# A change to a kernel

A Trainium2 kernel in Tile for eight cores. Each change is traced through the code before it is run; then its result is given, and at the end why.

## The inputs

From the reference program:

~~~python
D_MODEL = 2048
BATCH = 1
SEQ = 256
DEPTH = 1
N_META = 16
GRID_W = 64
C_HY = 1024
HY_ORDER = 2
HY_EMB = 33
HY_HID = 64
SHORT_K = 3
C_FN = 1024
FN_GROUPS = 4
C_NA = 1024
NA_HEADS = 16
NA_HEAD_DIM = C_NA // NA_HEADS
NA_KH_MAX = 8
NA_KW = 16
NA_QB = 16
NA_KU = 32
N_BRANCH = 3
EPS = 1e-6
NEG_INF = -1e30
SPLIT_SIZES = ((HY_ORDER + 1) * C_HY, C_HY, C_FN, C_FN, 3 * C_NA, C_NA, N_BRANCH * D_MODEL)
N_IN = sum(SPLIT_SIZES)
kernel_name = 'hybrid_hyena_fnet_natten_encoder'
_drawn_inputs = setup_float32
def setup_float32(seed: int = 0) -> dict:
    key = jax.random.key(0)
    ks = jax.random.split(key, 24)
    def nrm(k, shape, std):
        return std * jax.random.normal(k, shape, jnp.float32)
    L = SEQ + N_META
    decay0 = jnp.linspace(math.log(1e-2) / 1.5, math.log(1e-2) / 0.3, C_HY, dtype=jnp.float32)
    return {
        'x': nrm(ks[0], (BATCH, SEQ, D_MODEL), 1.0),
        'meta_tokens': nrm(ks[1], (N_META, D_MODEL), 1.0),
        'norm_g': 1.0 + nrm(ks[2], (DEPTH, D_MODEL), 0.02),
        'w_in': nrm(ks[3], (DEPTH, D_MODEL, N_IN), D_MODEL ** -0.5),
        'hy_conv_w': nrm(ks[4], (DEPTH, SHORT_K, (HY_ORDER + 1) * C_HY), SHORT_K ** -0.5),
        'hy_conv_b': nrm(ks[5], (DEPTH, (HY_ORDER + 1) * C_HY), 0.02),
        'hy_flt_w1': nrm(ks[6], (DEPTH, HY_EMB, HY_HID), HY_EMB ** -0.5),
        'hy_flt_b1': nrm(ks[7], (DEPTH, HY_HID), 0.1),
        'hy_flt_w2': nrm(ks[8], (DEPTH, HY_HID, HY_HID), HY_HID ** -0.5),
        'hy_flt_b2': nrm(ks[9], (DEPTH, HY_HID), 0.1),
        'hy_flt_w3': nrm(ks[10], (DEPTH, HY_HID, HY_HID), HY_HID ** -0.5),
        'hy_flt_b3': nrm(ks[11], (DEPTH, HY_HID), 0.1),
        'hy_flt_w4': nrm(ks[12], (DEPTH, HY_HID, HY_ORDER * 2 * C_HY), 0.5 * L ** -0.5),
        'hy_flt_freq': 1.0 + nrm(ks[13], (DEPTH, HY_HID), 0.1),
        'hy_decay': jnp.broadcast_to(decay0, (DEPTH, HY_ORDER, 2, C_HY)) + nrm(ks[14], (DEPTH, HY_ORDER, 2, C_HY), 0.1),
        'hy_skip': nrm(ks[15], (DEPTH, HY_ORDER, C_HY), 0.5),
        'na_rpb': nrm(ks[16], (DEPTH, NA_HEADS, 2 * NA_KH_MAX - 1, 2 * NA_KW - 1), 0.1),
        'na_meta_bias': nrm(ks[17], (DEPTH, NA_HEADS, N_META), 0.1),
        'w_branch_a': nrm(ks[18], (DEPTH, C_HY, D_MODEL), C_HY ** -0.5),
        'w_branch_b': nrm(ks[19], (DEPTH, C_FN, D_MODEL), C_FN ** -0.5),
        'w_branch_c': nrm(ks[20], (DEPTH, C_NA, D_MODEL), C_NA ** -0.5),
        'w_out': nrm(ks[21], (DEPTH, D_MODEL, D_MODEL), D_MODEL ** -0.5),
        'final_g': 1.0 + nrm(ks[22], (D_MODEL,), 0.02),
    }
def setup_float32(seed=0):
    import zlib
    import numpy as np
    out = dict(_drawn_inputs(seed))
    spreads = {}
    factors = {'norm_g': 4.802,
     'hy_conv_b': 3.776,
     'na_rpb': 50.936,
     'na_meta_bias': 173.157,
     'final_g': 22.656}
    for name, (base, spread) in spreads.items():
        noise = np.random.default_rng([zlib.crc32(name.encode()), seed]).standard_normal(out[name].shape)
        drawn = base * np.exp(spread * noise) if base else spread * noise
        out[name] = jnp.asarray(drawn.astype(out[name].dtype))
    for name, factor in factors.items():
        out[name] = (out[name] * factor).astype(out[name].dtype)
    return out
def setup_inputs():
    return {k: jnp.asarray(v).astype(jnp.bfloat16) for k, v in setup_float32(0).items()}
~~~

## The kernel

This version passes the check below. Parts that the changes do not touch are left out, as marked.

~~~python
import math
import ml_dtypes
import numpy as np
from concourse import bass, mybir
from concourse.replica_groups import get_cc_xor_peer_info
BF = mybir.dt.bfloat16
F32 = mybir.dt.float32
ACT = mybir.ActivationFunctionType
ALU = mybir.AluOpType
AX = mybir.AxisListType
L = 272
NM = 16
P = 128
ALL = ("core_a", "core_b", "hbm")
def input_shard_spec():
    return {
        "hy_decay": (None, None, None, ALL),
        "hy_skip": (None, None, ALL),
        "na_rpb": (None, ALL, None, None),
        "na_meta_bias": (None, ALL, None),
        "w_branch_a": (None, None, ALL),
        "w_branch_b": (None, None, ALL),
        "w_branch_c": (None, None, ALL),
        "w_out": (None, None, ALL),
        "final_g": (ALL,),
    }
def _bf(a):
    return np.ascontiguousarray(a.astype(np.float32).astype(ml_dtypes.bfloat16))
def _constants():
# ... lines 30 to 60 left out
    def main(m):
        n = m.shape[2]
        return _bf(m[:256].reshape(2, 128, 2, n).transpose(1, 0, 2, 3).reshape(128, 4, n))
    def main2(m):
        return _bf(m[:256].reshape(2, 128, -1).transpose(1, 0, 2))
    def block(parts, rows):
        out = np.zeros((rows, parts[0][1].shape[1]))
        for at, m in parts:
            out[at:at + m.shape[0]] = m
        return _bf(out)
# ... lines 71 to 78 left out
    early = np.concatenate([np.concatenate([negt, np.zeros((128, 1), f32)], 1).view(ml_dtypes.bfloat16),
                            _bf(np.eye(128)), _bf(mask), _bf(flip)], axis=1)
    feat = _bf(fpad)
    return dict(three, chm=_bf(chm), early=np.ascontiguousarray(early).view(f32), feat=feat)
def kernel(tc, ins, outs):
    nc = tc.nc
    C = {k: nc.inline_tensor(v, name="cst_" + k) for k, v in _constants().items()}
    pid = nc.sync.partition_id()
    pidp = nc.gpsimd.partition_id()
    out = outs[0]
    win = ins["w_in"].rearrange("o (k p) n -> p (o k) n", p=128)
    groups = [list(range(8))]
    E = mybir.EngineType
    with (
        tc.sbuf_pool(name="sb", bufs=1) as sb,
        tc.sbuf_pool(name="wk", bufs=2) as wk,
        tc.psum_pool(name="pz", bufs=3) as pz,
        tc.psum_pool(name="pt", bufs=2) as pt,
        tc.psum_pool(name="pm", bufs=3) as pm,
        tc.manual_schedule(engines={E.SP, E.Pool, E.PE}),
    ):
        def T(shape, name, dt=BF, tag=None):
            return sb.tile(list(shape), dt, name=name, tag=tag or name)
        mm = nc.tensor.matmul
        x2 = T((128, 2, 2048), "xtok")
        nc.sync.dma_start(out=x2[:, 0, :], in_=ins["x"][0, 0:128, :])
        early = T((128, 164), "early", F32)
        nc.scalar.dma_start(out=early[:], in_=C["early"][:, :])
        gx = T((128, 128), "gx")
        nc.vector.memset(gx[:], 0.0)
        nc.scalar.dma_start(out=gx[0:16, :], in_=bass.AP(ins["norm_g"], 0, [[128, 16], [1, 128]]))
        nc.scalar.dma_start(out=x2[:, 1, :], in_=ins["x"][0, 128:256, :])
        negt = early[:, 0:3]
        ident = early[:].bitcast(BF)[:, 8:136]
        mask = early[:].bitcast(BF)[:, 136:200]
        flip = early[:].bitcast(BF)[:, 200:328]
        feat = T((128, L), "feat")
        feats = feat[0:33, :]
        zt = T((128, 256), "zt")
        nc.vector.memset(zt[:], 0.0)
        xm = T((128, 2048), "xm")
        nc.vector.memset(xm[:], 0.0)
        sm = T((128, 128), "sm")
        nc.vector.memset(sm[:], 0.0)
        wz = {}
        def loadw(key, col, n):
            if key not in wz:
                wz[key] = T((128, 16, n), "wz_" + key, tag="xtok" if key == "mb" else None)
            nc.sync.dma_start(out=wz[key][:], in_=win[:, :, bass.ds(col, n)])
        wz["ma"] = T((128, 16, 256), "wz_ma")
        for a, b in ((0, 4), (4, 8), (8, 16)):
            nc.sync.dma_start(out=wz["ma"][:, a:b, :], in_=win[:, a:b, bass.ds(pid * 256 + 10240, 256)])
        nc.sync.dma_start(out=feat[:], in_=C["feat"][:, :])
        nc.sync.dma_start(out=xm[0:16, :], in_=ins["meta_tokens"][:, :])
        loadw("mc", pid * 256 + 10240 + 4096, 256)
        w2 = T((64, 64), "w2")
        nc.sync.dma_start(out=w2[:], in_=ins["hy_flt_w2"][0, :, :])
        w3 = T((64, 64), "w3")
        nc.sync.dma_start(out=w3[:], in_=ins["hy_flt_w3"][0, :, :])
        loadw("u", pid * 128, 128)
        xT = T((128, 16, L), "xT")
        xTs = T((128, 16, L), "xTs")
        ys = {b: T((128, 256), "ys_" + b) for b in "abc"}
        yg = {b: T((128, 8, 256), "yg_" + b) for b in "abc"}
        ms = [[T((128, 128), "ms%d%d" % (m, t)) for t in range(2)] for m in range(2)]
        mg = [[T((128, 8, 128), "mg%d%d" % (m, t)) for t in range(2)] for m in range(2)]
        fT = [T((128, 384), "fT%d" % i) for i in range(2)]
# ... lines 146 to 149 left out
        with tc.collective(replica_groups=groups, shared_outs=recvs, sems=12) as cc:
            def gather(dst, src, i):
                inc = cc.remote_dma_broadcast_einops(dst, src, remote_sem=cc.sems[i], repeat="R p f -> S p R f")
                cc.wait_inc(cc.sems[i], inc, acquire=[dst])
            w1 = T((33, 64), "w1")
            nc.gpsimd.dma_start(out=w1[:], in_=ins["hy_flt_w1"][0, :, :])
            for i, n in enumerate(("hy_flt_b1", "hy_flt_b2", "hy_flt_b3", "hy_flt_freq")):
                nc.gpsimd.dma_start(out=sm[i:1 + i, 0:64], in_=ins[n][:, :])
            fwd = T((128, 3, 896), "fwd")
            inv = T((128, 2, 2, 384), "inv")
            invr = T((128, 384), "invr")
            seqm = T((128, 2, 2, 256), "seqm")
            seqr = T((128, 256), "seqr")
            Ar = T((128, 128), "Ar")
            mhalf = T((128, 2), "mhalf", F32)
            nc.vector.memset(mhalf[:], -0.5)
            ones = T((128, 128), "ones")
            nc.vector.memset(ones[:], 1.0)
            ssq = T((128, 5), "ssq", F32)
            nc.vector.memset(ssq[:], 1.0)
            sin0 = T((128, 1), "sin0")
            nc.scalar.activation(sin0[:], mhalf[:, 0:1], ACT.Sin)
            pwarm = pt.tile([128, 256], F32, name="pwarm", tag="tp")
            def warm(n):
                for _ in range(n):
                    mm(pwarm[:], zt[:, 0:128], zt[:], start=True, stop=True)
            junk = xTs[:].rearrange("p k t -> p (k t)")
            msq = T((128, 3), "msq", F32)
            rst = T((128, 3), "rst", F32)
            rB = T((128, L), "rB")
            gT = T((128, 16), "gT", F32)
            with tc.manual_schedule(engines={E.DVE, E.Activation}):
                warm(15)
                pgx = pt.tile([128, 128], BF, name="pgx", tag="tp")
                nc.scalar.activation(junk[:, 1024:2048], x2[:, 0, 1024:2048], ACT.Square, accum_out=ssq[:, 1:2])
                for t in range(2):
                    for h in range(2):
                        p = pm.tile([128, 8, 128], BF, name="ptx", tag="mx")
                        for i in range(8):
                            nc.tensor.transpose(p[:, i, :], x2[:, t, (8 * h + i) * 128:(8 * h + i + 1) * 128], ident)
                            if (t, h, i) == (0, 0, 3):
                                nc.tensor.transpose(pgx[:], gx[:], ident)
                                nc.vector.tensor_copy(gT[:], pgx[:, 0:16])
                        lo = 16 + 128 * t
                        if h == 0:
                            for q in range(0, 8, 8 - 4 * t):
                                e = q + 8 - 4 * t
                                nc.vector.tensor_tensor(
                                    xT[:, q:e, lo:lo + 128], p[:, q:e, :],
                                    gT[:, q:e].unsqueeze(2).broadcast_to([128, e - q, 128]), ALU.mult)
                        else:
                            for i in range(8):
                                nc.scalar.activation(xT[:, 8 + i, lo:lo + 128], p[:, i, :], ACT.Copy, scale=gT[:, 8 + i:9 + i])
                nc.vector.scalar_tensor_tensor(
                    junk[:, 0:1024], x2[:, 0, 0:1024], 1.0, x2[:, 0, 0:1024], ALU.mult, ALU.mult, accum_out=ssq[:, 0:1])
                nc.vector.scalar_tensor_tensor(
                    junk[:, 2048:3328], x2[:, 1, 0:1280], 1.0, x2[:, 1, 0:1280], ALU.mult, ALU.mult, accum_out=ssq[:, 2:3])
                nc.scalar.activation(junk[:, 3328:4096], x2[:, 1, 1280:2048], ACT.Square, accum_out=ssq[:, 3:4])
                MAGIC = 12582912.0
                sins = []
                us_ = {}
                def sine_in(i, w, h_in):
                    ph = pm.tile([64, L], F32, name="ph", tag="mx")
                    mm(ph[:], w[:], h_in, start=True, stop=True)
                    u_ = T((64, L), "mlp_u%d" % i, F32, tag="mlp_u")
                    nc.scalar.activation(u_[:], ph[:], ACT.Identity, bias=fqb[:, i:1 + i], scale=fq[:])
                    us_[i] = u_
                def sine_mod(i):
                    u_ = us_[i]
                    r_ = T((64, L), "mlp_r%d" % i, F32, tag="mlp_r")
                    nc.vector.tensor_scalar(r_[:], u_[:], MAGIC, MAGIC, ALU.add, ALU.subtract)
                    nc.vector.tensor_tensor(u_[:], u_[:], r_[:], ALU.subtract)
                def sine_out(i, h_out):
                    sins.append(nc.scalar.activation(h_out, us_[i][:], ACT.Sin, scale=6.2831845))
                hh = [wk.tile([64, L], BF, name="mlp_h") for _ in range(2)]
                xres = T((128, 2, 256), "xres")
                nc.gpsimd.tensor_copy(xres[:], x2[:, :, bass.ds(pidp * 256, 256)])
                nc.gpsimd.memset(fwd[:, 0:2, 560:896], 0.0)
                nc.gpsimd.memset(fwd[:, 2, :], 0.0)
                h3 = T((64, 384), "h3")
                nc.gpsimd.memset(h3[:, 272:384], 0.0)
                nc.gpsimd.memset(inv[:, :, :, 272:384], 0.0)
                nc.gpsimd.memset(invr[:, 272:384], 0.0)
                nc.gpsimd.memset(seqr[:], 0.0)
                nc.gpsimd.memset(Ar[:], 0.0)
                pads = {}
                for n in ("upad", "x1pad", "vT"):
                    pads[n] = T((128, 384), n)
                    nc.gpsimd.memset(pads[n][:, 272:384], 0.0)
                qz = T((128, 2, 256), "qz")
                nc.gpsimd.memset(qz[:], 0.0)
                Vz = T((128, 2, 3, 128), "Vz")
                nc.gpsimd.memset(Vz[:], 0.0)
                pes = T((128, 4, 384), "pes")
                nc.gpsimd.memset(pes[:, :, 272:384], 0.0)
                for i in range(2):
                    nc.gpsimd.memset(fT[i][:, 272 + 32 * i:384], 0.0)
                cv = T((12, 128), "cv")
                nc.sync.dma_start(
                    out=cv[0:9, :],
                    in_=ins["hy_conv_w"].rearrange("o t (b c) -> (o t b) c", c=1024)[:, bass.ds(pid * 128, 128)])
                nc.sync.dma_start(
                    out=cv[9:12, :],
                    in_=ins["hy_conv_b"].rearrange("o (b c) -> (o b) c", c=1024)[:, bass.ds(pid * 128, 128)])
                loadw("x1", pid * 128 + 1024, 128)
                w4 = T((64, 4, 128), "w4")
                nc.sync.dma_start(
                    out=w4[:],
                    in_=ins["hy_flt_w4"].rearrange("o h (q c) -> (o h) q c", c=1024)[:, :, bass.ds(pid * 128, 128)])
                dec = T((128, 512), "dec")
                nc.sync.dma_start(
                    out=dec[:], in_=ins["hy_decay"].rearrange("a o d c -> a (o d c)")[0, :].partition_broadcast(128))
                skip = T((1, 256), "skip")
                nc.sync.dma_start(out=skip[:], in_=ins["hy_skip"].rearrange("a o c -> a (o c)"))
                loadw("fn", pid * 128 + 4096, 128)
                nc.sync.dma_start(out=fwd[:, 0:2, 0:560], in_=C["fwd"][:, :, :])
                nc.sync.dma_start(out=fwd[0:16, 2, 0:560], in_=C["fwd_t"][:, :])
                loadw("x2", pid * 128 + 2048, 128)
                nc.sync.dma_start(out=inv[:, :, :, 0:L].rearrange("p k c j -> p (k c) j"), in_=C["inv"][:, :, :])
                nc.sync.dma_start(out=invr[:, 0:L], in_=C["inv_r"][:, :])
                loadw("hg", pid * 128 + 3072, 128)
                loadw("q", pid * 128 + 6144, 128)
                loadw("k", pid * 128 + 7168, 128)
                rpt = T((128, 2, 256), "rpt")
                for h in range(2):
                    for lo in range(2):
                        nc.sync.dma_start(
                            out=rpt[64 * lo:64 * lo + 64, h, :],
                            in_=bass.AP(ins["na_rpb"], h * 465 + (5 - lo) * 31 - 48, [[1, 64], [1, 256]]))
                mbt = T((128, 2, 16), "mbt")
                nc.sync.dma_start(
                    out=mbt[:].rearrange("p h m -> p (h m)"),
                    in_=ins["na_meta_bias"].rearrange("a h m -> a (h m)")[0, :].partition_broadcast(128))
                loadw("v", pid * 128 + 8192, 128)
                loadw("ng", pid * 128 + 9216, 128)
                nc.sync.dma_start(out=seqm[:].rearrange("p k c j -> p (k c) j"), in_=C["seqm"][:, :, :])
                nc.sync.dma_start(out=seqr[0:64, :], in_=C["seqm_r"][:, :])
                chm = T((128, 2, 256), "chm")
                nc.sync.dma_start(out=chm[:], in_=C["chm"].rearrange("h (k p) n -> h p k n", p=128)[bass.ds(pid % 2, 1), :, :, :].rearrange("h p k n -> (h p) k n"))
                loadw("fg", pid * 128 + 5120, 128)
                loadw("mb", pid * 256 + 10240 + 2048, 256)
                wac = T((128, 16, 256), "wb_ac", tag="xT")
                wb = {"a": wac[:, 0:8], "c": wac[:, 8:16], "b": T((128, 8, 256), "wb_b", tag="xm")}
                for b in "acb":
                    nc.sync.dma_start(out=wb[b][:, :, :], in_=ins["w_branch_" + b].rearrange("o (k p) n -> p (o k) n", p=128))
                def zhalf(p, key, c0, lo, h, src=xTs):
                    for i in range(8 * h, 8 * h + 8):
                        mm(p[:, lo:L], wz[key][:, i, c0:c0 + 128], src[:, i, lo:L], start=(i == 0), stop=(i == 15))
                def zproj(key, c0=0, lo=0, between=None):
                    p = pz.tile([128, L], F32, name="pzt", tag="z")
                    zhalf(p, key, c0, lo, 0)
                    if between:
                        between()
                    zhalf(p, key, c0, lo, 1)
                    return p
                tg = {}
                def gate(p, b, m):
                    t = T((128, 256), "tg_%s%d" % (b, m))
                    nc.scalar.activation(t[:], p[:, 16:L], ACT.Tanh, scale=0.5)
                    tg[b, m] = t
                def merge_gate(b, m, between=None):
                    gate(zproj("m" + b, m * 128, 16, between), b, m)
                def short_conv(p, b, o, lo):
                    cw = lambda t: cvT[:, 3 * t + b:1 + 3 * t + b]
                    acc = wk.tile([128, L], F32, name="cacc")
                    nc.scalar.activation(acc[:, lo:L], p[:, lo:L], ACT.Identity, bias=cvT[:, 9 + b:10 + b], scale=cw(1))
                    a = max(lo, 1)
                    nc.vector.scalar_tensor_tensor(acc[:, a:L], p[:, a - 1:L - 1], cw(0), acc[:, a:L], ALU.mult, ALU.add)
                    nc.vector.scalar_tensor_tensor(o[:, lo:L - 1], p[:, lo + 1:L], cw(2), acc[:, lo:L - 1], ALU.mult, ALU.add)
                    nc.vector.tensor_copy(o[:, L - 1:L], acc[:, L - 1:L])
                def gate2(p, name):
                    th = wk.tile([128, 256], F32, name="gth")
                    nc.scalar.activation(th[:], p[:, 16:L], ACT.Tanh, scale=0.5)
                    g = T((128, 256), name)
                    nc.vector.scalar_tensor_tensor(g[:], th[:], 1.0, p[:, 16:L], ALU.add, ALU.mult)
                    return g
                def to_tok(src, name):
                    p = pt.tile([128, 3, 128], BF, name="ptt", tag="tp")
                    for k in range(3):
                        nc.tensor.transpose(p[:, k, :], src[:, k * 128:(k + 1) * 128], ident)
                    t = T((128, 3, 128), name)
                    nc.scalar.activation(t[:], p[:], ACT.Copy)
                    return t
                def spectrum(v, o):
                    V = wk.tile([128, 2, 384], BF, name="Vs")
                    for c, cols in ((0, (0, 128, 512)), (1, (256, 384))):
                        pv = pm.tile([128, 3, 128], F32, name="pv", tag="mx")
# ... lines 337 to 339 left out
                        n = 128 * len(cols)
                        nc.scalar.activation(V[:, c, 0:n], pv[:].rearrange("p a b -> p (a b)")[:, 0:n], ACT.Copy)
                    t1 = wk.tile([128, 2, 256], BF, name="sp1")
                    t2 = wk.tile([128, 2, 256], BF, name="sp2")
                    kr = Kf[:, 0, o, :, :].rearrange("p a b -> p (a b)").unsqueeze(1).broadcast_to([128, 2, 256])
                    ki = Kf[:, 1, o, :, :].rearrange("p a b -> p (a b)").unsqueeze(1).broadcast_to([128, 2, 256])
                    nc.vector.tensor_tensor(t1[:], V[:, :, 0:256], kr, ALU.mult)
                    nc.vector.tensor_tensor(t2[:], V[:, :, 0:256], ki, ALU.mult)
                    R = wk.tile([128, 5, 128], BF, name="spR")
                    Rf = R[:].rearrange("p a b -> p (a b)")
                    nc.vector.tensor_tensor(Rf[:, 0:256], t1[:, 0, :], t2[:, 1, :], ALU.add)
                    nc.vector.tensor_tensor(Rf[:, 256:512], t1[:, 1, :], t2[:, 0, :], ALU.subtract)
                    nc.vector.tensor_tensor(Rf[:, 512:640], V[:, 0, 256:384], Kr[:, o, :], ALU.mult)
                    return R
                pe_ = {}
                zs = {}
                def early_gate(b, m, h):
                    if h == 0:
                        pe_[b, m] = pz.tile([128, L], F32, name="pzt", tag="z")
                    zhalf(pe_[b, m], "m" + b, m * 128, 16, h, xT)
                def rescale(b, m):
                    zs[b, m] = T((128, 256), "zs_%s%d" % (b, m))
                    nc.vector.tensor_tensor(zs[b, m][:], pe_[b, m][:, 16:L], rB[:, 16:L], ALU.mult)
                early_gate("a", 0, 0)
                early_gate("a", 1, 0)
                pmt = pt.tile([128, 16, 16], BF, name="pmt", tag="tp")
                for i in range(16):
                    nc.tensor.transpose(pmt[:, i, :], xm[0:16, i * 128:(i + 1) * 128], ident[0:16, 0:16])
                nc.scalar.activation(junk[:, 0:2048], xm[:], ACT.Square, accum_out=ssq[:, 4:5])
                early_gate("a", 0, 1)
                nc.vector.tensor_tensor(ssq[:, 0:4:2], ssq[:, 0:4:2], ssq[:, 1:4:2], ALU.add)
                nc.vector.tensor_scalar(msq[:, 0:2], ssq[:, 0:4:2], 1.0 / 2048.0, 1e-6, ALU.mult, ALU.add)
                nc.gpsimd.tensor_tensor(rst[:, 0:2], msq[:, 0:2], mhalf[:], ALU.pow)
                nc.vector.tensor_tensor(
                    xT[:, :, 0:16], pmt[:], gT[:].unsqueeze(2).broadcast_to([128, 16, 16]), ALU.mult)
                early_gate("a", 1, 1)
                psm = pt.tile([128, 128], BF, name="psm", tag="tp")
                nc.tensor.transpose(psm[:], sm[:], ident)
                fb = T((64, 4), "fb", F32)
                nc.vector.tensor_copy(fb[:], psm[0:64, 0:4])
                fq = T((64, 1), "fq", F32)
                nc.vector.tensor_scalar(fq[:], fb[:, 3:4], 1.0 / (2.0 * math.pi), None, ALU.mult)
                fqb = T((64, 3), "fqb", F32)
                nc.vector.tensor_scalar(fqb[:], fb[:, 0:3], fq[:], None, ALU.mult)
                nc.vector.tensor_scalar(msq[:, 2:3], ssq[:, 4:5], 1.0 / 2048.0, 1e-6, ALU.mult, ALU.add)
                nc.gpsimd.tensor_tensor(rst[:, 2:3], msq[:, 2:3], mhalf[:, 0:1], ALU.pow)
                dg = T((128, 2, 128), "dg")
                nc.vector.tensor_tensor(
                    dg[:], ident.unsqueeze(1).broadcast_to([128, 2, 128]),
                    rst[:, 0:2].unsqueeze(2).broadcast_to([128, 2, 128]), ALU.mult)
                dm = T((128, 16), "dm")
                nc.vector.tensor_scalar(dm[:], ident[:, 0:16], rst[:, 2:3], None, ALU.mult)
                sine_in(0, w1, feats)
                sine_mod(0)
                early_gate("c", 0, 0)
                pB = pt.tile([128, L], F32, name="pB", tag="tp")
                mm(pB[:, 16:L], ones[:], dg[:].rearrange("p t c -> p (t c)"), start=True, stop=True)
                mm(pB[:, 0:16], ones[:], dm[:], start=True, stop=True)
                nc.scalar.activation(rB[:], pB[:], ACT.Copy)
                sine_out(0, hh[0][:])
                early_gate("c", 0, 1)
                rescale("a", 0)
                rescale("a", 1)
                def scale_tokens(c):
                    nc.vector.tensor_tensor(
                        xTs[:, 4 * c:4 * c + 4, :], xT[:, 4 * c:4 * c + 4, :],
                        rB[:].unsqueeze(1).broadcast_to([128, 4, L]), ALU.mult)
                sine_in(1, w2, hh[0][:])
                scale_tokens(0)
                sine_mod(1)
                sine_out(1, hh[1][:])
                early_gate("c", 1, 0)
                for c in range(1, 4):
                    scale_tokens(c)
                early_gate("c", 1, 1)
                pcv = pt.tile([128, 12], BF, name="pcv", tag="tp")
                nc.tensor.transpose(pcv[:], cv[:], ident[0:12, 0:12])
                sine_in(2, w3, hh[1][:])
                sine_mod(2)
                sine_out(2, h3[:, 0:L])
                rescale("c", 0)
                rescale("c", 1)
                cvT = T((128, 12), "cvT", F32)
                nc.vector.tensor_copy(cvT[:], pcv[:])
                ad = T((128, 512), "ad", F32)
                nc.vector.scalar_tensor_tensor(ad[:], dec[:], -1.0, dec[:], ALU.mult, ALU.max)
            kk = T((128, 3, 4, 128), "kk")
            ksum = T((128, 3, 2, 128), "ksum")
            kdif = T((128, 3, 2, 128), "kdif")
            def filters():
                for k in range(3):
                    pk = pm.tile([128, 512], F32, name="pk", tag="mx")
                    mm(pk[:], h3[:, k * 128:(k + 1) * 128], w4[:].rearrange("h q c -> h (q c)"), start=True, stop=True)
                    ex = wk.tile([128, 512], F32, name="ex")
                    nc.scalar.activation(ex[:], ad[:], ACT.Exp, scale=negt[:, k:k + 1])
                    nc.vector.tensor_tensor(kk[:, k, :, :].rearrange("p q c -> p (q c)"), pk[:], ex[:], ALU.mult)
                nc.vector.tensor_copy(
                    kk[0:1, 0, :, :].rearrange("p (o d) c -> p o d c", d=2)[:, :, 1, :],
                    skip[:].rearrange("p (o c) -> p o c", o=2))
            def filter_parts(dst, a, b, op):
                for k in range(3):
                    kv = kk[:, k, :, :].rearrange("p (o d) c -> p o d c", d=2)
                    nc.vector.tensor_tensor(dst[:, k, :, :], kv[:, :, a, :], kv[:, :, b, :], op)
            upad, x1pad, vT = pads["upad"], pads["x1pad"], pads["vT"]
            with tc.manual_schedule(engines={E.DVE, E.Activation}):
                pu = zproj("u")
                px1 = zproj("x1", between=filters)
                short_conv(pu, 0, upad, 0)
                filter_parts(ksum, 0, 1, ALU.add)
                filter_parts(kdif, 1, 0, ALU.subtract)
                short_conv(px1, 1, x1pad, 0)
                for b in "ac":
                    for m in range(2):
                        t = T((128, 256), "tg_%s%d" % (b, m))
                        nc.scalar.activation(t[:], zs[b, m][:], ACT.Tanh, scale=0.5)
                        tg[b, m] = t
                for dst, src in ((576, 512), (608, 544), (640, 512), (736, 512), (800, 544)):
                    nc.gpsimd.tensor_copy(fwd[:, :, dst:dst + 16], fwd[:, :, src:src + 16])
                nc.gpsimd.tensor_scalar(fwd[:, :, 832:848], fwd[:, :, 544:560], -1.0, None, ALU.mult)
                pf = zproj("fn")
                nc.scalar.activation(fT[0][:, 0:L], pf[:], ACT.Copy)
                nc.scalar.activation(fT[0][:, 288:304], pf[:, 256:L], ACT.Copy)
            for arm in tc.SwitchCoreId([E.Pool], n=128):
                peer = get_cc_xor_peer_info(arm.logical % 128, 1)
                cc.remote_dma(fT[1][:, 0:304], fT[0][:, 0:304], remote_sem=cc.sems[11], pid=peer.peer_pid,
                              routing_id=peer.peer_routing_id, dma_engine_mask=peer.peer_dma_mask)
            cc.wait_inc(cc.sems[11], 16, acquire=[fT[1][:, 0:304]])
            uT = to_tok(upad, "uT")
            Kf = T((128, 2, 2, 2, 128), "Kf")
            for m in range(2):
                pK = pm.tile([128, 2, 256], F32, name="pK", tag="mx")
                for c in range(2):
                    src = ksum if c == 0 else kdif
                    for k in range(3):
                        mm(pK[:, c, :], fwd[:, k, c * 256 + m * 128:c * 256 + (m + 1) * 128],
                           src[:, k, :, :].rearrange("p o c -> p (o c)"), start=(k == 0), stop=(k == 2))
                nc.scalar.activation(Kf[:, 0, :, m, :], pK[:, 0, :].rearrange("p (o c) -> p o c", o=2), ACT.Copy)
                nc.vector.tensor_copy(Kf[:, 1, :, m, :], pK[:, 1, :].rearrange("p (o c) -> p o c", o=2))
            Kr = T((128, 2, 128), "Kr")
            pK = pm.tile([128, 256], F32, name="pKr", tag="mx")
            for i in range(6):
                k, c = i // 2, i % 2
                mm(pK[:], fwd[:, k, 640 + 128 * c:768 + 128 * c],
                   (ksum if c == 0 else kdif)[:, k, :, :].rearrange("p o c -> p (o c)"), start=(i == 0), stop=(i == 5))
            nc.scalar.activation(Kr[:].rearrange("p o c -> p (o c)"), pK[:], ACT.Copy)
            R1 = spectrum(uT, 0)
            px2 = zproj("x2")
            x2 = T((128, L), "x2c")
            short_conv(px2, 2, x2, 16)
            x1T = to_tok(x1pad, "x1T")
            pc = pm.tile([128, 3, 128], F32, name="pc", tag="mx")
            for m in range(3):
                for i in range(5):
                    lhs = inv[:, i % 2, i // 2, m * 128:(m + 1) * 128] if i < 4 else invr[:, m * 128:(m + 1) * 128]
                    mm(pc[:, m, :], lhs, R1[:, i, :], start=(i == 0), stop=(i == 4))
            z2 = T((128, 3, 128), "z2")
# ... lines 496 to 498 left out
            xga = T((128, 256), "xga")
            nc.vector.scalar_tensor_tensor(xga[:], sg[:], 0.25, x2[:, 16:L], ALU.mult, ALU.mult)
            R2 = spectrum(z2, 1)
            pq = zproj("q", 0, 16)
            nc.scalar.activation(qz[0:64, 0, :], pq[0:64, 16:L], ACT.Copy, scale=0.125)
            nc.vector.tensor_scalar(qz[64:128, 1, :], pq[64:128, 16:L], 0.125, None, ALU.mult)
            pk_ = zproj("k")
            kT = T((128, L), "kT")
            nc.vector.tensor_copy(kT[:], pk_[:])
            pya = pm.tile([128, 256], F32, name="pya", tag="mx")
            for i in range(5):
                rhs = inv[:, i % 2, i // 2, 16:272] if i < 4 else invr[:, 16:272]
                mm(pya[:], R2[:, i, :], rhs, start=(i == 0), stop=(i == 4))
            nc.vector.tensor_tensor(ys["a"][:], pya[:], xga[:], ALU.mult)
            gather(yg["a"][:], ys["a"][:], 0)
            rp = T((128, 2, 6, 64), "rp")
            for h in range(2):
                win6 = rpt[:, h, 0:64].unsqueeze(1).broadcast_to([128, 6, 64])
                win6 = bass.AP(win6.tensor, win6.offset, [win6.ap[0], [31, 6], [1, 64]])
                nc.vector.tensor_tensor(rp[:, h], win6, mask.unsqueeze(1).broadcast_to([128, 6, 64]), ALU.add)
            pv_ = zproj("v")
            nc.scalar.activation(vT[:, 0:L], pv_[:], ACT.Copy)
            def scores(h, t):
                ps = pm.tile([128, L], F32, name="ps", tag="mx")
                mm(ps[:], qz[:, h, t * 128:(t + 1) * 128], kT[:], start=True, stop=False)
                mm(ps[:, 16:L], flip, rp[:, h, 2 - 2 * t:6 - 2 * t, :].rearrange("p j c -> p (j c)"), start=False, stop=False)
                mm(ps[:, 0:16], ident, mbt[:, h, :], start=False, stop=True)
                nmx = wk.tile([128, 1], F32, name="nmx")
                nc.vector.tensor_reduce(nmx[:], ps[:], axis=AX.X, op=ALU.max, negate=True)
                pe = pes[:, 2 * h + t, 0:L]
                sme = wk.tile([128, 1], F32, name="sme")
                nc.scalar.activation(pe, ps[:], ACT.Exp, bias=nmx[:], accum_out=sme[:])
                rs = wk.tile([128, 1], F32, name="rs")
                nc.vector.reciprocal(rs[:], sme[:])
                nc.vector.tensor_scalar(pe, pe, rs[:], None, ALU.mult)
            PT = T((128, 2, 3, 256), "PT")
            def probs(h):
                ptp = pt.tile([128, 3, 256], BF, name="ptp", tag="tp")
                for t in range(2):
                    for k in range(3):
                        nc.tensor.transpose(ptp[:, k, t * 128:(t + 1) * 128], pes[:, 2 * h + t, k * 128:(k + 1) * 128], ident)
                if h == 0:
                    nc.scalar.activation(PT[:, h, :, :], ptp[:], ACT.Copy)
                else:
                    nc.vector.tensor_copy(PT[:, h, :, :], ptp[:])
# ... lines 544 to 547 left out
            ptv = pt.tile([128, 3, 128], BF, name="ptv", tag="tp")
# ... lines 549 to 552 left out
            def attend():
                po = pm.tile([128, 256], F32, name="po", tag="mx")
                for i in range(6):
                    h, k = i // 3, i % 3
                    mm(po[:], Vz[:, h, k, :], PT[:, h, k, :], start=(i == 0), stop=(i == 5))
                nc.vector.scalar_tensor_tensor(ys["c"][:], po[:], 0.25, sgc[:], ALU.mult, ALU.mult)
                gather(yg["c"][:], ys["c"][:], 1)
# ... lines 560 to 562 left out
            A = T((128, 2, 256), "A")
            for k in range(3):
                pa = pm.tile([128, 256], F32, name="pa", tag="mx")
# ... lines 566 to 572 left out
            def seq_dft():
                pyb = pm.tile([128, 256], F32, name="pyb", tag="mx")
                for i in range(4):
                    k, c = i // 2, i % 2
                    mm(pyb[:], A[:, k, c * 128:(c + 1) * 128], seqm[:, k, c, :], start=(i == 0), stop=False)
                mm(pyb[:], Ar[:], seqr[:], start=False, stop=True)
                nc.vector.tensor_tensor(ys["b"][:], pyb[:], sgb[:], ALU.mult)
                gather(yg["b"][:], ys["b"][:], 2)
# ... lines 581 to 584 left out
            def load_out(m, a, b):
                nc.sync.dma_start(out=wo[:, 8 * m + a:8 * m + b, :], in_=wout[m, :, a:b, :])
# ... lines 587 to 590 left out
            def branch(b, m, t0, n):
                p = pm.tile([128, n], F32, name="pb", tag="mx")
                for r in range(8):
                    mm(p[:], wb[b][:, r, m * 128:(m + 1) * 128], yg[b][:, r, t0:t0 + n], start=(r == 0), stop=(r == 7))
                t = wk.tile([128, 256], F32, name="mt_" + b, tag={"a": "cacc", "c": "gth", "b": "sp1"}[b])[:, 0:n]
# ... lines 596 to 622 left out
            with tc.manual_schedule(engines={E.DVE, E.Activation}):
                def project(t, cols):
                    ps_ = [pm.tile([128, 128], F32, name="pout", tag="mx") for _ in cols]
# ... lines 626 to 632 left out
                    for po_, c in zip(ps_, cols):
                        h = hs[t][c]
                        jk = wk.tile([128, 128], BF, name="jk")
# ... lines 636 to 646 left out
                def rms(t):
                    tot = T((128, 1), "tot%d" % t, F32)
                    jt = T((128, 16), "jt%d" % t, F32)
                    nc.vector.scalar_tensor_tensor(
                        jt[:], hg[t][:].rearrange("p a r c -> p (a r) c")[:, :, 64], 1.0 / 2048.0,
                        eps[:].broadcast_to([128, 16]), ALU.mult, ALU.add, accum_out=tot[:])
                    fr_ = T((128, 1), "frs%d" % t, F32)
                    nc.vector.reciprocal(tot[:], tot[:])
                    nc.scalar.activation(fr_[:], tot[:], ACT.Sqrt)
                    return fr_
                def scale(eng, t, r0, r1, fr_):
                    src, dst = hb[t][:, :, r0:r1, 0:128].rearrange("p a r c -> p r a c"), oo[t][:, r0:r1]
                    if eng == "v":
                        nc.vector.tensor_scalar(dst, src, fr_[:], None, ALU.mult)
                    else:
                        nc.scalar.activation(dst, src, ACT.Copy, scale=fr_[:])
                def store(eng, t, r0, r1):
                    eng.dma_start(out=out[0, t * 128:(t + 1) * 128, r0 * 256:r1 * 256],
                                  in_=oo[t][:, r0:r1].rearrange("p r a c -> p (r a c)"))
# ... lines 666 to 680 left out
~~~

## The check

Each version is built for the chip and then run in the instruction-level simulator with its race detector on. The run must end, and the outputs must be finite and agree with the reference within bounds. A version can fail by a data race, a semaphore race, a deadlock, NaN or inf, wrong values, a read of memory that it has not written, or a refusal by the build. The simulator fills memory that was never written with NaN and refuses most reads of bytes that still belong to an earlier tile. Tile gives a tile its slot at its first write; tiles of one tag take their slots in the order in which the code first writes them, while other ready work may be reordered; a deadlock over slots is found when the kernel is built.

## Change 1, to the kernel above

~~~diff
--- before.py
+++ after.py
@@ -128,9 +128,14 @@
         wz["ma"] = T((128, 16, 256), "wz_ma")
         for a, b in ((0, 4), (4, 8), (8, 16)):
             nc.sync.dma_start(out=wz["ma"][:, a:b, :], in_=win[:, a:b, bass.ds(pid * 256 + 10240, 256)])
-        nc.sync.dma_start(out=feat[:], in_=C["feat"][:, :])
         nc.sync.dma_start(out=xm[0:16, :], in_=ins["meta_tokens"][:, :])
-        loadw("mc", pid * 256 + 10240 + 4096, 256)
+        wz["mc"] = T((128, 16, 256), "wz_mc")
+        for h in range(2):
+            nc.sync.dma_start(
+                out=wz["mc"][:, 8 * h:8 * h + 8, :],
+                in_=win[:, 8 * h:8 * h + 8, bass.ds(pid * 256 + 10240 + 4096, 256)])
+            if h == 0:
+                nc.sync.dma_start(out=feat[:], in_=C["feat"][:, :])
         w2 = T((64, 64), "w2")
         nc.sync.dma_start(out=w2[:], in_=ins["hy_flt_w2"][0, :, :])
         w3 = T((64, 64), "w3")
@@ -165,7 +170,7 @@
             nc.vector.memset(mhalf[:], -0.5)
             ones = T((128, 128), "ones")
             nc.vector.memset(ones[:], 1.0)
-            ssq = T((128, 5), "ssq", F32)
+            ssq = T((128, 6), "ssq", F32)
             nc.vector.memset(ssq[:], 1.0)
             sin0 = T((128, 1), "sin0")
             nc.scalar.activation(sin0[:], mhalf[:, 0:1], ACT.Sin)
@@ -181,30 +186,29 @@
             with tc.manual_schedule(engines={E.DVE, E.Activation}):
                 warm(15)
                 pgx = pt.tile([128, 128], BF, name="pgx", tag="tp")
-                nc.scalar.activation(junk[:, 1024:2048], x2[:, 0, 1024:2048], ACT.Square, accum_out=ssq[:, 1:2])
+                nc.tensor.transpose(pgx[:], gx[:], ident)
+                nc.scalar.activation(junk[:, 2048:3072], x2[:, 0, 1024:2048], ACT.Square, accum_out=ssq[:, 1:2])
+                nc.vector.tensor_copy(gT[:], pgx[:, 0:16])
                 for t in range(2):
-                    for h in range(2):
-                        p = pm.tile([128, 8, 128], BF, name="ptx", tag="mx")
-                        for i in range(8):
-                            nc.tensor.transpose(p[:, i, :], x2[:, t, (8 * h + i) * 128:(8 * h + i + 1) * 128], ident)
-                            if (t, h, i) == (0, 0, 3):
-                                nc.tensor.transpose(pgx[:], gx[:], ident)
-                                nc.vector.tensor_copy(gT[:], pgx[:, 0:16])
-                        lo = 16 + 128 * t
-                        if h == 0:
-                            for q in range(0, 8, 8 - 4 * t):
-                                e = q + 8 - 4 * t
-                                nc.vector.tensor_tensor(
-                                    xT[:, q:e, lo:lo + 128], p[:, q:e, :],
-                                    gT[:, q:e].unsqueeze(2).broadcast_to([128, e - q, 128]), ALU.mult)
+                    lo = 16 + 128 * t
+                    for q in range(0, 16, 4):
+                        pool, tag = {(0, 12): (pz, "z"), (1, 0): (pt, "tp")}.get((t, q), (pm, "mx"))
+                        p = pool.tile([128, 4, 128], BF, name="ptx", tag=tag)
+                        for i in range(4):
+                            nc.tensor.transpose(p[:, i, :], x2[:, t, (q + i) * 128:(q + i + 1) * 128], ident)
+                        if q < 8 or (t, q) == (1, 8):
+                            nc.vector.tensor_tensor(
+                                xT[:, q:q + 4, lo:lo + 128], p[:],
+                                gT[:, q:q + 4].unsqueeze(2).broadcast_to([128, 4, 128]), ALU.mult)
                         else:
-                            for i in range(8):
-                                nc.scalar.activation(xT[:, 8 + i, lo:lo + 128], p[:, i, :], ACT.Copy, scale=gT[:, 8 + i:9 + i])
-                nc.vector.scalar_tensor_tensor(
-                    junk[:, 0:1024], x2[:, 0, 0:1024], 1.0, x2[:, 0, 0:1024], ALU.mult, ALU.mult, accum_out=ssq[:, 0:1])
-                nc.vector.scalar_tensor_tensor(
-                    junk[:, 2048:3328], x2[:, 1, 0:1280], 1.0, x2[:, 1, 0:1280], ALU.mult, ALU.mult, accum_out=ssq[:, 2:3])
-                nc.scalar.activation(junk[:, 3328:4096], x2[:, 1, 1280:2048], ACT.Square, accum_out=ssq[:, 3:4])
+                            for i in range(q, q + 4):
+                                nc.scalar.activation(xT[:, i, lo:lo + 128], p[:, i - q, :], ACT.Copy, scale=gT[:, i:i + 1])
+                for t in range(2):
+                    nc.vector.scalar_tensor_tensor(
+                        junk[:, 1024 * t:1024 * t + 1024], x2[:, t, 0:1024], 1.0, x2[:, t, 0:1024],
+                        ALU.mult, ALU.mult, accum_out=ssq[:, 2 * t:1 + 2 * t])
+                nc.scalar.activation(junk[:, 3072:4096], x2[:, 1, 1024:2048], ACT.Square, accum_out=ssq[:, 3:4])
+                nc.scalar.activation(junk[:, 2048:3584], xm[:, 512:2048], ACT.Square, accum_out=ssq[:, 5:6])
                 MAGIC = 12582912.0
                 sins = []
                 us_ = {}
@@ -292,9 +296,11 @@
                 wb = {"a": wac[:, 0:8], "c": wac[:, 8:16], "b": T((128, 8, 256), "wb_b", tag="xm")}
                 for b in "acb":
                     nc.sync.dma_start(out=wb[b][:, :, :], in_=ins["w_branch_" + b].rearrange("o (k p) n -> p (o k) n", p=128))
-                def zhalf(p, key, c0, lo, h, src=xTs):
-                    for i in range(8 * h, 8 * h + 8):
+                def zpart(p, key, c0, lo, a, b, src=xTs):
+                    for i in range(a, b):
                         mm(p[:, lo:L], wz[key][:, i, c0:c0 + 128], src[:, i, lo:L], start=(i == 0), stop=(i == 15))
+                def zhalf(p, key, c0, lo, h):
+                    zpart(p, key, c0, lo, 8 * h, 8 * h + 8)
                 def zproj(key, c0=0, lo=0, between=None):
                     p = pz.tile([128, L], F32, name="pzt", tag="z")
                     zhalf(p, key, c0, lo, 0)
@@ -353,51 +359,55 @@
                     return R
                 pe_ = {}
                 zs = {}
-                def early_gate(b, m, h):
-                    if h == 0:
+                def early_gate(b, m, lo, hi):
+                    if lo == 0:
                         pe_[b, m] = pz.tile([128, L], F32, name="pzt", tag="z")
-                    zhalf(pe_[b, m], "m" + b, m * 128, 16, h, xT)
+                    zpart(pe_[b, m], "m" + b, m * 128, 16, lo, hi, xT)
                 def rescale(b, m):
                     zs[b, m] = T((128, 256), "zs_%s%d" % (b, m))
                     nc.vector.tensor_tensor(zs[b, m][:], pe_[b, m][:, 16:L], rB[:, 16:L], ALU.mult)
-                early_gate("a", 0, 0)
-                early_gate("a", 1, 0)
+                for lo in (0, 4):
+                    for m in range(2):
+                        early_gate("a", m, lo, lo + 4)
+                early_gate("a", 0, 8, 16)
+                nc.vector.tensor_tensor(ssq[:, 0:4:2], ssq[:, 0:4:2], ssq[:, 1:4:2], ALU.add)
+                nc.vector.tensor_scalar(msq[:, 0:2], ssq[:, 0:4:2], 1.0 / 2048.0, 1e-6, ALU.mult, ALU.add)
+                nc.gpsimd.tensor_tensor(rst[:, 0:2], msq[:, 0:2], mhalf[:], ALU.pow)
+                nc.vector.scalar_tensor_tensor(
+                    junk[:, 0:512], xm[:, 0:512], 1.0, xm[:, 0:512], ALU.mult, ALU.mult, accum_out=ssq[:, 4:5])
                 pmt = pt.tile([128, 16, 16], BF, name="pmt", tag="tp")
                 for i in range(16):
                     nc.tensor.transpose(pmt[:, i, :], xm[0:16, i * 128:(i + 1) * 128], ident[0:16, 0:16])
-                nc.scalar.activation(junk[:, 0:2048], xm[:], ACT.Square, accum_out=ssq[:, 4:5])
-                early_gate("a", 0, 1)
-                nc.vector.tensor_tensor(ssq[:, 0:4:2], ssq[:, 0:4:2], ssq[:, 1:4:2], ALU.add)
-                nc.vector.tensor_scalar(msq[:, 0:2], ssq[:, 0:4:2], 1.0 / 2048.0, 1e-6, ALU.mult, ALU.add)
-                nc.gpsimd.tensor_tensor(rst[:, 0:2], msq[:, 0:2], mhalf[:], ALU.pow)
-                nc.vector.tensor_tensor(
-                    xT[:, :, 0:16], pmt[:], gT[:].unsqueeze(2).broadcast_to([128, 16, 16]), ALU.mult)
-                early_gate("a", 1, 1)
                 psm = pt.tile([128, 128], BF, name="psm", tag="tp")
                 nc.tensor.transpose(psm[:], sm[:], ident)
+                early_gate("a", 1, 8, 16)
+                nc.vector.tensor_tensor(ssq[:, 4:5], ssq[:, 4:5], ssq[:, 5:6], ALU.add)
+                nc.vector.tensor_scalar(msq[:, 2:3], ssq[:, 4:5], 1.0 / 2048.0, 1e-6, ALU.mult, ALU.add)
+                nc.gpsimd.tensor_tensor(rst[:, 2:3], msq[:, 2:3], mhalf[:, 0:1], ALU.pow)
                 fb = T((64, 4), "fb", F32)
                 nc.vector.tensor_copy(fb[:], psm[0:64, 0:4])
                 fq = T((64, 1), "fq", F32)
                 nc.vector.tensor_scalar(fq[:], fb[:, 3:4], 1.0 / (2.0 * math.pi), None, ALU.mult)
                 fqb = T((64, 3), "fqb", F32)
                 nc.vector.tensor_scalar(fqb[:], fb[:, 0:3], fq[:], None, ALU.mult)
-                nc.vector.tensor_scalar(msq[:, 2:3], ssq[:, 4:5], 1.0 / 2048.0, 1e-6, ALU.mult, ALU.add)
-                nc.gpsimd.tensor_tensor(rst[:, 2:3], msq[:, 2:3], mhalf[:, 0:1], ALU.pow)
+                nc.vector.tensor_tensor(
+                    xT[:, :, 0:16], pmt[:], gT[:].unsqueeze(2).broadcast_to([128, 16, 16]), ALU.mult)
                 dg = T((128, 2, 128), "dg")
                 nc.vector.tensor_tensor(
                     dg[:], ident.unsqueeze(1).broadcast_to([128, 2, 128]),
                     rst[:, 0:2].unsqueeze(2).broadcast_to([128, 2, 128]), ALU.mult)
                 dm = T((128, 16), "dm")
                 nc.vector.tensor_scalar(dm[:], ident[:, 0:16], rst[:, 2:3], None, ALU.mult)
+                early_gate("c", 0, 0, 8)
                 sine_in(0, w1, feats)
                 sine_mod(0)
-                early_gate("c", 0, 0)
+                early_gate("c", 1, 0, 8)
                 pB = pt.tile([128, L], F32, name="pB", tag="tp")
                 mm(pB[:, 16:L], ones[:], dg[:].rearrange("p t c -> p (t c)"), start=True, stop=True)
                 mm(pB[:, 0:16], ones[:], dm[:], start=True, stop=True)
                 nc.scalar.activation(rB[:], pB[:], ACT.Copy)
                 sine_out(0, hh[0][:])
-                early_gate("c", 0, 1)
+                early_gate("c", 0, 8, 16)
                 rescale("a", 0)
                 rescale("a", 1)
                 def scale_tokens(c):
@@ -408,10 +418,9 @@
                 scale_tokens(0)
                 sine_mod(1)
                 sine_out(1, hh[1][:])
-                early_gate("c", 1, 0)
                 for c in range(1, 4):
                     scale_tokens(c)
-                early_gate("c", 1, 1)
+                early_gate("c", 1, 8, 16)
                 pcv = pt.tile([128, 12], BF, name="pcv", tag="tp")
                 nc.tensor.transpose(pcv[:], cv[:], ident[0:12, 0:12])
                 sine_in(2, w3, hh[1][:])
~~~

### Trace

1. The diff, hunk by hunk.
 - `feat` DMA moves between the two halves of the `mc` load; `wz["mc"]` is now created explicitly. SP queue only.
 - `ssq` grows from 5 to 6 float32 columns.
 - The prologue's transposes: `ptx` becomes eight `[128, 4, 128]` BF tiles. Six use `pm`/"mx", one `pz`/"z" at (t, q) = (0, 12), one `pt`/"tp" at (1, 0). `pgx` moves ahead of them. The `junk` ranges change, and a Square of `xm[:, 512:2048]` goes to `ssq[:, 5:6]`.
 - `zhalf` is split into `zpart` with explicit bounds.
 - `early_gate` takes `lo, hi`. The "a" gates are interleaved in fours, and statistics and `pmt`/`psm` move.
 - `early_gate("c", 1, 0, 8)` moves ahead of `pB`; its second part stays after `scale_tokens`.

2. The `mc` load. Halves 0 and 1 write `wz["mc"][:, 0:8, :]` and `[:, 8:16, :]`, together all 16 blocks. Both read columns from `pid * 256 + 14336`, width 256, as `loadw` did. `feat` is written whole before `feats` is read by `sine_in(0, ...)`. Later `loadw` calls use other keys, so nothing reloads `mc`. Tile tracks the writes of a tile that a matmul reads, so both halves are waited for.

3. `ssq` columns. `memset(ssq[:], 1.0)` covers six. Columns 0 and 2 come from the DVE loop (`2 * t`), 1 and 3 from ScalarE. Column 4 comes from `xm[:, 0:512]`, column 5 from `xm[:, 512:2048]`. The add over `0:4:2` and `1:4:2` pairs 0+1 and 2+3; the later add pairs 4+5. Each row is counted once: 0:1024 plus 1024:2048 for tokens, 0:512 plus 512:2048 for meta. Every column is written under its own name before its add.

4. Does `junk` race? ScalarE writes 2048:3072, 3072:4096 and 2048:3584. DVE writes 0:1024, 1024:2048 and 0:512. The two engines' ranges are disjoint, and each engine's overlaps are with itself. `junk` is a view of `xTs`, 16 × 272 = 4352 columns, so 4096 fits. The real values come later, from `scale_tokens`, which writes all of `xTs` on DVE; that overlap with ScalarE is a dependency that Tile orders, by tile access history.

5. Prologue transposes, first trips. (0, 0) writes four blocks of an "mx" tile, and DVE evacuates it with `gT[:, 0:4]`. (0, 4) is the same with `gT[:, 4:8]`. (0, 8) goes to ScalarE as four activations, blocks 8 to 11. (0, 12) is a "z" tile, blocks 12 to 15, by ScalarE. Then (1, 0) is "tp" by DVE, (1, 4) "mx" by DVE, (1, 8) "mx" by DVE, and (1, 12) "mx" by ScalarE. Together blocks 0 to 15 of both token halves are written once. `gT` is copied from `pgx` ahead of all of them. A tile is 4 × 128 × 2 = 1024 bytes, inside one 2 KiB bank. The transposes write the input's bf16 dtype, in aligned pairs, so the Trainium skill's PSUM page gives each element its own address.

6. The "tp" tag, two slots. First writes run `pwarm`, `pgx`, `ptx`(1, 0), `pmt`, `psm`, `pB`, `pcv`. `ptx`(1, 0) takes the slot of `pwarm`, whose matmuls are finished earlier on PE. `pmt` follows the `gT` copy. `psm` needs `ptx`(1, 0) evacuated by a DVE multiply that comes early. `pB` needs `pmt` released by the multiply into `xT[:, :, 0:16]`, which on DVE sits before `dg` and waits only on `pmt` and `gT`. Meanwhile `fb` waits only on `psm`, which PE issues ahead. No cycle on this tag.

7. The early gates' contents. For "a", the loop gives m = 0 blocks 0:4, m = 1 blocks 0:4, m = 0 blocks 4:8, m = 1 blocks 4:8, then 8:16 for each. `start=(i == 0)` and `stop=(i == 15)` occur once per group. The two groups are in separate tiles of `pz`, so one group's start does not clear the other's bits. `lo` in `zpart` is 16, so columns 0:16 of `xT` are not read, and the later write of them does no harm.

8. The "z" tag, three slots: `tc.psum_pool(name="pz", bufs=3)`. First writes in code order:
 - `ptx`(0, 12): slot 0.
 - `pe_["a", 0]`: slot 1.
 - `pe_["a", 1]`: slot 2.
 - `pe_["c", 0]`, at `early_gate("c", 0, 0, 8)`: slot 0, after ScalarE's four copies out of `ptx`.
 - `pe_["c", 1]`, at `early_gate("c", 1, 0, 8)`: a fourth live gate tile.

 Can `pe_["c", 1]` get a slot? `pe_["c", 0]` is not read until `rescale("c", 0)`, much later. The nearest to be freed are `pe_["a", 0]` and `pe_["a", 1]`, whose only reader is `rescale`:
 `nc.vector.tensor_tensor(zs[b, m][:], pe_[b, m][:, 16:L], rB[:, 16:L], ALU.mult)`.

9. What does `rescale("a", 0)` wait for? It reads `rB`, written by `nc.scalar.activation(rB[:], pB[:], ACT.Copy)`. That reads `pB`, written by the matmuls `mm(pB[:, 16:L], ones[:], dg...)` and `mm(pB[:, 0:16], ones[:], dm[:], ...)`. In the new code those two stand after `early_gate("c", 1, 0, 8)`. PE is in `tc.manual_schedule(engines={E.SP, E.Pool, E.PE})`, so its instructions keep code order. The inner block adds DVE and Activation.

 The chain closes. `c`1's first matmul waits for a "z" slot. The slot waits for `rescale("a", 0)`, that waits for `rB`, that waits for `pB`, and `pB` stands behind `c`1 on PE.

10. Could something break it? The old code put `early_gate("c", 1, 0)` after both `rescale("a", ...)` calls and after the `pB` matmuls, so its slot came from `a`0 with `rB` already reachable. With `c`0 as the third tile the old order used exactly three. The new order needs four at once before the first can be freed. `ptx`'s use of the tag is not the cause; it frees early, and slot 0 goes to `c`0. `pz` cannot get a fourth slot beside the other pools as they stand: `bufs` 3 + 2 + 3 fills the eight banks.

11. Remaining places. The pow instructions on GpSimd read and write SBUF only. `sine_in`'s "mx" tile follows evacuated `ptx` tiles. `zhalf` lost its `src` argument, and the printed callers, in `zproj`, do not pass it. The omitted lines are not needed for the chain in steps 8 and 9.

12. Weighing. The copies, sums and tile splits of steps 2 to 7 hold. The slot cycle on "z" does not depend on timing: with PE in code order no schedule frees a slot for `pe_["c", 1]`. A slot deadlock is found when the kernel is built, so it should be met before any value is computed. The forecast is a deadlock, with the remaining doubt in whether the inner manual block keeps PE's code order.

Verdict before the run: it deadlocks (chance of passing: 4 in 100).

### Result

The version deadlocked.

~~~text
concourse.bass_interp.DeadlockException: Deadlock detected!
Tile pzt_441 (needed by I-442, InstMatmult from kernel.py::301) is waiting for a slot of tag 'z' of pool 'pz' (bufs=3); all of that tag's slots are held by pzt_354, pzt_359, pzt_425.
Tile wb_ac_349 (needed by I-351, InstDMACopy from kernel.py::298) is waiting for a slot of tag 'xT' of pool 'sb' (bufs=1); all of that tag's slots are held by xT_145.
If the tiles on a line above must be live at the same time, raise bufs= for their tag or give some of them another tag.
Core 0, ins I-352, InstDMACopy from kernel.py::298 deadlocked waiting for instruction I-351, InstDMACopy from kernel.py::298 to start in instruction I-352
Core 0, ins I-353, InstDMACopy from kernel.py::298 deadlocked waiting for instruction I-352, InstDMACopy from kernel.py::298 to start in instruction I-353
Core 0, ins I-443, InstMatmult from kernel.py::301 deadlocked waiting for instruction I-442, InstMatmult from kernel.py::301 to start in instruction I-443
Core 0, ins I-444, InstMatmult from kernel.py::301 deadlocked waiting for instruction I-443, InstMatmult from kernel.py::301 to start in instruction I-444
Core 0, ins I-451, InstMatmult from kernel.py::406 deadlocked waiting for instruction I-449, InstMatmult from kernels/tile_own_f
~~~

## Trying a fix

Steps 8 to 10 found this fault. In the message `pzt_441` is `pe_["c", 1]`; the holders `pzt_354`, `pzt_359`, `pzt_425` are `a`0, `a`1, `c`0. `wb_ac_349` only waits behind it for the readers of `xT_145`. The message's tail is cut.

~~~diff
--- before.py
+++ after.py
@@ -402,5 +402,4 @@
                 sine_in(0, w1, feats)
                 sine_mod(0)
-                early_gate("c", 1, 0, 8)
                 pB = pt.tile([128, L], F32, name="pB", tag="tp")
                 mm(pB[:, 16:L], ones[:], dg[:].rearrange("p t c -> p (t c)"), start=True, stop=True)
@@ -411,4 +410,5 @@
                 rescale("a", 0)
                 rescale("a", 1)
+                early_gate("c", 1, 0, 8)
                 def scale_tokens(c):
                     nc.vector.tensor_tensor(
~~~

On PE the `pB` matmuls now precede `c`1, so `rB` and `rescale("a", 0)` can finish and free a "z" slot; the sine matmuls behind `c`1 feed neither. The last reads of `xT` then run and `wb_ac` gets its bytes. The block order within `c`1 and its sum stay the same. The "tp" and "mx" orders close no cycle. What remains is a race or a wrong value that the deadlock hid, which looks unlikely. Chance of passing: 92 in 100.

The patched version passed the check.

The run confirms that the slot cycle on "z" is gone and that nothing it hid fails the check; the patched version was not run on a chip. The patch cures the fault. It gives up the start of "c" 1 ahead of `pB` and of "c" 0's second half, but keeps it ahead of `sine_in(1, ...)`. By the code, a place directly after the `pB` matmuls would also do; no run tested that.

## Why change 1 failed

The rule comes from the code and the message together: the slots of a tag are finite, and PE, in `manual_schedule`, issues as written. A matmul may therefore not wait for a slot whose release depends on a later matmul of the same engine.

Before the change, "c" 1 was first written after both `pB` matmuls and both "a" rescales, so three slots sufficed.

On a chip. The build stops while the instructions are being ordered, so no program exists and nothing reaches a chip.

The trace in hindsight. Steps 8 and 9 decided it, and the message confirms three holders and a fourth tile.

Step 6 errs in "`pB` needs `pmt` released": slots come from the free pool, and `psm`'s slot is freed by the copy into `fb`, earlier on DVE. Its "waits only on `pmt` and `gT`" and "`fb` waits only on `psm`" hold for operands; DVE is manual, so both also stand behind the `ssq` additions, which wait for ScalarE. Neither affects the finding.

The doubt in step 12 about PE keeping its order is settled by the message's line in which I-451, the first matmul into `pB`, waits for I-449, a matmul numbered after the blocked I-442. Steps 8 and 9 used no left-out line. The patched version changes only where "c" 1 begins, and it passed, which agrees with steps 2 to 7 finding the copies, sums and tile splits sound.

To carry over. When a matmul group is moved earlier on an engine kept in code order, count the tiles of its tag alive at the new place, and if they fill its slots, check whether the release of every one of them depends on an instruction that now stands behind it.
